# Seven-product (Winograd) form for part of the FFN gate and up projections, with reworked PSUM bank use, SBUF budget and loading of p

A Trainium2 kernel in Tile, reviewed for correctness before it was run.

## The reference

~~~python
import jax, jax.numpy as jnp
from jax import lax
import numpy as np
D_MODEL = 2048
BATCH = 1
SEQ = 256
DEPTH = 1
PLE_DIM = 256
ATTN_HEADS = 8
ATTN_HEAD_DIM = 128
ATTN_BLOCK = 128
MLSTM_HEADS = 4
MLSTM_QK_DIM = 128
MLSTM_V_DIM = 256
MLSTM_CHUNK = 64
CONV_WIDTH = 4
ATTN_WIDTH = ATTN_HEADS * ATTN_HEAD_DIM
MLSTM_QK_WIDTH = MLSTM_HEADS * MLSTM_QK_DIM
MLSTM_WIDTH = MLSTM_HEADS * MLSTM_V_DIM
MIX_WIDTH = ATTN_WIDTH + MLSTM_WIDTH
D_FF = -(-8 * D_MODEL // (3 * 256)) * 256
IN_WIDTHS = (ATTN_WIDTH, ATTN_WIDTH, ATTN_WIDTH, ATTN_HEADS,
             MLSTM_QK_WIDTH, MLSTM_QK_WIDTH, MLSTM_WIDTH, MLSTM_HEADS, MLSTM_HEADS, MLSTM_WIDTH)
IN_COLS = sum(IN_WIDTHS)
EPS = 1e-6
kernel_name = 'fox_mlstm_parallel_hybrid_block'
def rms_norm(u, w):
    uf = u.astype(jnp.float32)
    y = uf * lax.rsqrt(jnp.mean(uf * uf, axis=-1, keepdims=True) + EPS)
    return y.astype(u.dtype) * w
def causal_dwconv(u, w, b):
    K, C = w.shape
    out = lax.conv_general_dilated(u, w[:, None, :], window_strides=(1,), padding=[(K - 1, 0)],
                                   dimension_numbers=('NWC', 'WIO', 'NWC'), feature_group_count=C)
    return out + b
def forgetting_attention(q, k, v, logf):
    B, S, H, d = q.shape
    q = q.transpose(0, 2, 1, 3)
    k = k.transpose(0, 2, 1, 3)
    v = v.transpose(0, 2, 1, 3)
    c = jnp.cumsum(logf, axis=1).transpose(0, 2, 1)
    kpos = jnp.arange(S)
    scale = d ** -0.5
    def block(bi):
        start = bi * ATTN_BLOCK
        qb = lax.dynamic_slice_in_dim(q, start, ATTN_BLOCK, axis=2)
        cb = lax.dynamic_slice_in_dim(c, start, ATTN_BLOCK, axis=2)
        s = jnp.einsum('bhqd,bhkd->bhqk', qb, k).astype(jnp.float32) * scale
        s = s + cb[..., :, None] - c[..., None, :]
        qpos = start + jnp.arange(ATTN_BLOCK)
        s = jnp.where(kpos[None, :] <= qpos[:, None], s, -jnp.inf)
        pr = jax.nn.softmax(s, axis=-1).astype(v.dtype)
        return jnp.einsum('bhqk,bhkd->bhqd', pr, v)
    o = lax.map(block, jnp.arange(S // ATTN_BLOCK))
    return o.transpose(1, 0, 3, 2, 4).reshape(B, S, H * d)
def mlstm_chunkwise(q, k, v, i_pre, logf):
    B, H, S, dk = q.shape
    dv = v.shape[-1]
    L = MLSTM_CHUNK
    NC = S // L
    qc = jnp.moveaxis(q.reshape(B, H, NC, L, dk), 2, 0)
    kc = jnp.moveaxis(k.reshape(B, H, NC, L, dk), 2, 0)
    vc = jnp.moveaxis(v.reshape(B, H, NC, L, dv), 2, 0)
    ic = jnp.moveaxis(i_pre.reshape(B, H, NC, L), 2, 0)
    fc = jnp.moveaxis(logf.reshape(B, H, NC, L), 2, 0)
    causal = jnp.tril(jnp.ones((L, L), dtype=bool))
    def step(carry, xs):
        C, n, m = carry
        qt, kt, vt, it, ft = xs
        b = jnp.cumsum(ft, axis=-1)
        D = b[..., :, None] - b[..., None, :] + it[..., None, :]
        D = jnp.where(causal, D, -jnp.inf)
        inter = b + m[..., None]
        m_t = jnp.maximum(inter, jnp.max(D, axis=-1))
        w_intra = jnp.exp(D - m_t[..., None])
        w_inter = jnp.exp(inter - m_t)
        s_qk = jnp.einsum('bhtd,bhsd->bhts', qt, kt) * w_intra
        num = jnp.einsum('bhts,bhsv->bhtv', s_qk, vt) + w_inter[..., None] * jnp.einsum('bhvd,bhtd->bhtv', C, qt)
        den = jnp.sum(s_qk, axis=-1) + w_inter * jnp.einsum('bhd,bhtd->bht', n, qt)
        h = num / jnp.maximum(jnp.abs(den), jnp.exp(-m_t))[..., None]
        bL = b[..., -1]
        g = bL[..., None] - b + it
        m_new = jnp.maximum(bL + m, jnp.max(g, axis=-1))
        ws = jnp.exp(g - m_new[..., None])
        wc = jnp.exp(bL + m - m_new)
        C_new = wc[..., None, None] * C + jnp.einsum('bhs,bhsv,bhsd->bhvd', ws, vt, kt)
        n_new = wc[..., None] * n + jnp.einsum('bhs,bhsd->bhd', ws, kt)
        return (C_new, n_new, m_new), h
    init = (jnp.zeros((B, H, dv, dk), jnp.float32), jnp.zeros((B, H, dk), jnp.float32), jnp.zeros((B, H), jnp.float32))
    _, hs = lax.scan(step, init, (qc, kc, vc, ic, fc))
    return jnp.moveaxis(hs, 0, 2).reshape(B, H, S, dv)
def setup_inputs(seed: int = 0) -> dict:
    key = jax.random.key(seed)
    ks = jax.random.split(key, 24)
    f32 = jnp.float32
    def nrm(k, shape, scale):
        return jax.random.normal(k, shape, f32) * scale
    def gain(k, shape):
        return 1.0 + 0.01 * jax.random.normal(k, shape, f32)
    return {
        'x': nrm(ks[0], (BATCH, SEQ, D_MODEL), 1.0),
        'p': nrm(ks[1], (DEPTH, BATCH, SEQ, PLE_DIM), 1.0),
        'w_norm_mix': gain(ks[2], (DEPTH, D_MODEL)),
        'w_in': nrm(ks[3], (DEPTH, D_MODEL, IN_COLS), D_MODEL ** -0.5),
        'fox_f_bias': jnp.linspace(1.0, 5.0, ATTN_HEADS, dtype=f32)[None, :] + nrm(ks[4], (DEPTH, ATTN_HEADS), 0.1),
        'q_norm_w': gain(ks[5], (DEPTH, ATTN_HEAD_DIM)),
        'k_norm_w': gain(ks[6], (DEPTH, ATTN_HEAD_DIM)),
        'mlstm_conv_w': nrm(ks[7], (DEPTH, CONV_WIDTH, 2 * MLSTM_QK_WIDTH), CONV_WIDTH ** -0.5),
        'mlstm_conv_b': nrm(ks[8], (DEPTH, 2 * MLSTM_QK_WIDTH), 0.01),
        'mlstm_i_bias': nrm(ks[9], (DEPTH, MLSTM_HEADS), 0.1),
        'mlstm_f_bias': jnp.linspace(3.0, 6.0, MLSTM_HEADS, dtype=f32)[None, :] + nrm(ks[10], (DEPTH, MLSTM_HEADS), 0.1),
        'mlstm_out_norm_w': gain(ks[11], (DEPTH, MLSTM_WIDTH)),
        'w_out': nrm(ks[12], (DEPTH, MIX_WIDTH, D_MODEL), MIX_WIDTH ** -0.5),
        'w_norm_ffn': gain(ks[13], (DEPTH, D_MODEL)),
        'w_ffn_gate': nrm(ks[14], (DEPTH, D_MODEL, D_FF), D_MODEL ** -0.5),
        'w_ffn_up': nrm(ks[15], (DEPTH, D_MODEL, D_FF), D_MODEL ** -0.5),
        'w_ffn_down': nrm(ks[16], (DEPTH, D_FF, D_MODEL), D_FF ** -0.5),
        'w_norm_ple': gain(ks[17], (DEPTH, D_MODEL)),
        'w_ple_gate': nrm(ks[18], (DEPTH, D_MODEL, D_MODEL), D_MODEL ** -0.5),
        'w_ple_proj': nrm(ks[19], (DEPTH, PLE_DIM, D_MODEL), PLE_DIM ** -0.5),
        'w_ple_post_norm': gain(ks[20], (DEPTH, D_MODEL)),
    }
def reference(x, p, w_norm_mix, w_in, fox_f_bias, q_norm_w, k_norm_w, mlstm_conv_w, mlstm_conv_b,
              mlstm_i_bias, mlstm_f_bias, mlstm_out_norm_w, w_out, w_norm_ffn, w_ffn_gate, w_ffn_up,
              w_ffn_down, w_norm_ple, w_ple_gate, w_ple_proj, w_ple_post_norm):
    B, S, _ = x.shape
    f32 = jnp.float32
    split_points = np.cumsum(IN_WIDTHS)[:-1].tolist()
    for i in range(DEPTH):
        h = rms_norm(x, w_norm_mix[i])
        proj = h @ w_in[i]
        aq, ak, av, af, mq, mk, mv, mi, mf, mo = jnp.split(proj, split_points, axis=-1)
        aq = rms_norm(aq.reshape(B, S, ATTN_HEADS, ATTN_HEAD_DIM), q_norm_w[i])
        ak = rms_norm(ak.reshape(B, S, ATTN_HEADS, ATTN_HEAD_DIM), k_norm_w[i])
        av = av.reshape(B, S, ATTN_HEADS, ATTN_HEAD_DIM)
        a_logf = jax.nn.log_sigmoid(af.astype(f32) + fox_f_bias[i].astype(f32))
        attn_out = forgetting_attention(aq, ak, av, a_logf)
        mqk = jax.nn.silu(causal_dwconv(jnp.concatenate([mq, mk], axis=-1), mlstm_conv_w[i], mlstm_conv_b[i]))
        mq, mk = jnp.split(mqk, 2, axis=-1)
        mq = mq.reshape(B, S, MLSTM_HEADS, MLSTM_QK_DIM).transpose(0, 2, 1, 3).astype(f32) * (MLSTM_QK_DIM ** -0.5)
        mk = mk.reshape(B, S, MLSTM_HEADS, MLSTM_QK_DIM).transpose(0, 2, 1, 3).astype(f32)
        mv = mv.reshape(B, S, MLSTM_HEADS, MLSTM_V_DIM).transpose(0, 2, 1, 3).astype(f32)
        m_i = (mi.astype(f32) + mlstm_i_bias[i].astype(f32)).transpose(0, 2, 1)
        m_logf = jax.nn.log_sigmoid(mf.astype(f32) + mlstm_f_bias[i].astype(f32)).transpose(0, 2, 1)
        ht = mlstm_chunkwise(mq, mk, mv, m_i, m_logf)
        ht = rms_norm(ht.transpose(0, 2, 1, 3), jnp.ones((), f32)).reshape(B, S, MLSTM_WIDTH)
        mlstm_out = (ht.astype(x.dtype) * mlstm_out_norm_w[i]) * jax.nn.sigmoid(mo)
        x = x + jnp.concatenate([attn_out, mlstm_out], axis=-1) @ w_out[i]
        h2 = rms_norm(x, w_norm_ffn[i])
        x = x + (jax.nn.silu(h2 @ w_ffn_gate[i]) * (h2 @ w_ffn_up[i])) @ w_ffn_down[i]
        gate = jax.nn.sigmoid(rms_norm(x, w_norm_ple[i]) @ w_ple_gate[i])
        e = rms_norm(p[i] @ w_ple_proj[i], w_ple_post_norm[i])
        x = x + gate * e
    return x
_first_inputs = setup_inputs
def setup_inputs(seed=0):
    import zlib
    import numpy as np
    out = dict(_first_inputs(seed))
    spreads = {}
    factors = {'w_norm_mix': 8.0,
     'q_norm_w': 8.0,
     'k_norm_w': 8.0,
     'mlstm_conv_b': 64.0,
     'mlstm_i_bias': 64.0,
     'mlstm_out_norm_w': 56.984,
     'w_norm_ffn': 31.635,
     'w_norm_ple': 64.0,
     'w_ple_post_norm': 64.0}
    for name, (base, spread) in spreads.items():
        noise = np.random.default_rng([zlib.crc32(name.encode()), seed]).standard_normal(out[name].shape)
        drawn = base * np.exp(spread * noise) if base else spread * noise
        out[name] = __import__('jax').numpy.asarray(drawn.astype(out[name].dtype))
    for name, factor in factors.items():
        out[name] = (out[name] * factor).astype(out[name].dtype)
    return out
_narrow_inputs = setup_inputs
def setup_inputs(seed=0):
    out = dict(_narrow_inputs(seed))
    wider = {'mlstm_conv_b': 5.03,
     'mlstm_out_norm_w': 4.53,
     'w_norm_ffn': 4.36,
     'w_norm_ple': 12.0,
     'w_ple_post_norm': 12.0}
    for name, times in wider.items():
        mean = out[name].mean()
        out[name] = (mean + times * (out[name] - mean)).astype(out[name].dtype)
    return out
_drawn_inputs = setup_inputs
def setup_inputs(seed=0):
    import zlib
    import numpy as np
    out = dict(_drawn_inputs(seed))
    spreads = {}
    factors = {'w_norm_ple': 4.287, 'w_ple_post_norm': 7.599}
    for name, (base, spread) in spreads.items():
        noise = np.random.default_rng([zlib.crc32(name.encode()), seed]).standard_normal(out[name].shape)
        drawn = base * np.exp(spread * noise) if base else spread * noise
        out[name] = __import__('jax').numpy.asarray(drawn.astype(out[name].dtype))
    for name, factor in factors.items():
        out[name] = (out[name] * factor).astype(out[name].dtype)
    return out
~~~

## The kernel before

This version passed the check below.

~~~python
from contextlib import ExitStack, contextmanager
import concourse.bass as bass
import concourse.tile as tile
from concourse import mybir
from concourse.masks import make_identity
F32 = mybir.dt.float32
F32R = mybir.dt.float32r
BF16 = mybir.dt.bfloat16
I32 = mybir.dt.int32
AF = mybir.ActivationFunctionType
ALU = mybir.AluOpType
AX = mybir.AxisListType
P = 128
EPS = 1e-6
NEG = -1e30
def block_kernel(ctx, tc, x, p, w_norm_mix, w_in, fox_f_bias, q_norm_w, k_norm_w, conv_w, conv_b,
                 i_bias, f_bias, out_norm_w, w_out, w_norm_ffn, w_gate, w_up, w_down, w_norm_ple,
                 w_ple_gate, w_ple_proj, w_ple_post, out):
    nc = tc.nc
    x, p, out = x[0], p[0, 0], out[0]
    w_in, w_out, w_gate, w_up, w_down = w_in[0], w_out[0], w_gate[0], w_up[0], w_down[0]
    w_ple_gate, w_ple_proj = w_ple_gate[0], w_ple_proj[0]
    D = x.shape[1]
    DFF = w_gate.shape[1]
    KD = D // P
    const = ctx.enter_context(tc.tile_pool(name="const", bufs=1))
    res = ctx.enter_context(tc.tile_pool(name="res", bufs=1))
    act = ctx.enter_context(tc.tile_pool(name="act", bufs=8))
    wpool = ctx.enter_context(tc.tile_pool(name="wpool", bufs=4))
    quads = ctx.enter_context(tc.tile_pool(name="quads", bufs=1))
    small = ctx.enter_context(tc.tile_pool(name="small", bufs=2))
    dram = ctx.enter_context(tc.tile_pool(name="dram", bufs=2, space=bass.MemoryType.DRAM))
    ps = ctx.enter_context(tc.tile_pool(name="ps", bufs=2, space=bass.MemoryType.PSUM))
    ident = const.tile([P, P], F32, name="ident")
    make_identity(nc, ident)
    zeros = quads.tile([P, 1024], BF16, name="tq")[:, 0:512]
    nc.vector.memset(zeros, 0.0)
    busy = ps.tile([P, 512], F32, name="sc")
    def keep_busy(n):
        for _ in range(n):
            nc.tensor.matmul(busy, zeros[:, 0:P], zeros, start=True, stop=True)
    keep_busy(6)
    xres = res.tile([P, 2, D], F32, name="xres")
    x_v = x.rearrange("(b p) k -> p b k", p=P)
    rows_a = const.tile([16, P], F32, name="rows_a")
    def load_x(c0, c1):
        nc.sync.dma_start(out=xres[:, :, c0:c1], in_=x_v[:, :, c0:c1])
    rows_b = const.tile([82, P], F32, name="rows_b")
    def load_rows_b():
        r0 = 0
        for src in (w_norm_ffn[0], w_norm_ple[0], out_norm_w[0], conv_w[0].rearrange("t c -> (t c)"), conv_b[0],
                    q_norm_w[0], k_norm_w[0]):
            nr = src.shape[0] // P
            nc.sync.dma_start(out=rows_b[r0:r0 + nr, :], in_=src.rearrange("(a c) -> a c", c=P))
            r0 += nr
        for c0, src in ((0, fox_f_bias[0]), (8, f_bias[0]), (12, i_bias[0])):
            nc.sync.dma_start(out=gb[:, c0:c0 + src.shape[0]], in_=src.partition_broadcast(P))
    gb = const.tile([P, 16], F32, name="gb")
    vec_a = const.tile([P, 16], F32, name="vec_a")
    vec_b = const.tile([P, 82], F32, name="vec_b")
    def load_vec(rows, vec, n):
        t = ps.tile([P, 512], F32, name="tr")
        nc.tensor.transpose(t[:, 0:n], rows, ident[0:n, 0:n])
        nc.vector.tensor_copy(vec, t[:, 0:n])
    v_ffn, v_ple, v_on, v_cw, v_cb = 0, 16, 32, 40, 72
    v_q, v_k = 80, 81
    @contextmanager
    def in_order(engines):
        traced = nc.cur_bb.bb.instructions
        start = len(traced)
        yield
        last = {}
        for ins in list(traced[start:]):
            if ins.engine in engines:
                if ins.engine in last:
                    tc.add_manual_dep(ins, last[ins.engine].name,
                                      mybir.DependencyInfo(mybir.DependencyClass.NoSync, mybir.DependencyReason.DATA),
                                      reason="in_order")
                last[ins.engine] = ins
    def rsqrt(y, ss, scale, shape):
        v = small.tile(shape, F32, name="rs_v")
        t = small.tile(shape, F32, name="rs_t")
        nc.vector.tensor_scalar(v, ss, scale, EPS, ALU.mult, ALU.add)
        nc.vector.tensor_scalar(t.bitcast(I32), v.bitcast(I32), 1, None, ALU.logical_shift_right)
        nc.vector.tensor_scalar(y.bitcast(I32), t.bitcast(I32), -1, 0x5f3759df, ALU.mult, ALU.add)
        for _ in range(3):
            nc.vector.tensor_tensor(t, y, y, op=ALU.mult)
            nc.vector.scalar_tensor_tensor(t, v, -0.5, t, op0=ALU.mult, op1=ALU.mult)
            nc.vector.scalar_tensor_tensor(y, t, 1.5, y, op0=ALU.add, op1=ALU.mult)
    def sumsq(dst, src):
        sq = small.tile([P, 512], BF16, name="sq")
        n = src.shape[-1]
        nc.scalar.activation(sq[:, 0:n], src, AF.Square, accum_out=dst)
    def new_act():
        return (act.tile([P, 4, 256], F32R, name="act_h"), act.tile([P, 4, 256], F32R, name="act_l"))
    def split(dst, k, nk, src, scales=None):
        def part(a, k, nk):
            v = a[:, k:k + nk, :]
            return v if len(src.shape) == 3 else v.rearrange("p k (t r) -> p k t r", r=32)
        if scales is None:
            hi, lo = part(dst[0], k, nk), part(dst[1], k, nk)
            nc.scalar.copy(hi, src)
            nc.vector.tensor_tensor(lo, src, hi.bitcast(F32), op=ALU.subtract)
            return
        for j in range(nk):
            nc.scalar.activation(part(dst[0], k + j, 1), src[:, j:j + 1], AF.Copy, scale=scales[j])
        for j in range(nk):
            nc.vector.scalar_tensor_tensor(part(dst[1], k + j, 1), src[:, j:j + 1], scales[j],
                                           part(dst[0], k + j, 1).bitcast(F32), op0=ALU.mult, op1=ALU.subtract)
    bg = []
    class Task:
        def __init__(self, steps, after=()):
            self.steps, self.after, self.done = steps, after, False
            bg.append(self)
        def step(self):
            said = next(self.steps, bg)
            if said is bg:
                self.done = True
                bg.remove(self)
            return said
    def advance(count):
        for t in [t for t in bg if all(a.done for a in t.after)]:
            if count and t.step() is not held:
                count -= 1
    made_by = {}
    def transpose_pair(srcs):
        t = ps.tile([P, 2, 256], F32, name="tr")
        for j in range(2):
            for b in range(2):
                nc.tensor.transpose(t[:, j, b * P:(b + 1) * P], srcs(b, j), ident)
        return t
    def transpose_in(dst, srcs, k0, n, scales=None):
        for j0 in range(0, n, 2):
            if j0:
                yield
            t = transpose_pair(lambda b, j: srcs(b, j0 + j))
            split(dst, k0 + j0, 2, t, scales and scales[j0:j0 + 2])
    held = []
    def transposed(srcs, gap=2):
        while held:
            yield held
        held.append(srcs)
        t = quads.tile([P, 2, 4, 4, 32], F32, name="tq")
        for b in range(2):
            nc.vector.transpose(t[:, b], srcs(b).rearrange("p (k j c) -> p j k c", k=4, j=4))
        yield
        d = dram.tile([4, 32, 2, 4, P], F32, name="swap")
        for i in range(4):
            nc.gpsimd.dma_start(out=d[:, :, :, i, :].rearrange("j c b e -> c b j e"),
                                in_=t[32 * i:32 * i + 32].rearrange("c b j k r -> c b j (k r)"))
        for _ in range(gap):
            yield
        q = quads.tile([P, 8, 4, 32], F32, name="quad")
        nc.gpsimd.dma_start(out=q.rearrange("p t k r -> p (t k r)"), in_=d.rearrange("j c b i e -> (j c) (b i e)"))
        for _ in range(gap):
            yield
        return q.rearrange("p t k r -> p k t r")
    def split_by_blocks(dst, srcs, scales=None, gap=2):
        tv = yield from transposed(srcs, gap)
        for k in range(0, 4, 2):
            split(dst, k, 2, tv[:, k:k + 2], scales and scales[k:k + 2])
            if not k:
                yield
        held.pop()
    def linear(w, acts, c0, n, pieces=None, before=None, load=None, width=2):
        po = [ps.tile([P, 512], F32, name=f"acc{b}") for b in range(2)]
        total = w.shape[0] // P
        if pieces is None:
            step = 1024 // n if n < 512 else 2
            pieces = [(k, min(step, total - k)) for k in range(0, total, step)]
        count = 0
        ready = []
        def fetch(i):
            kt, nk = pieces[i]
            if load is not None:
                load(kt)
            def piece(name, dt):
                return wpool.tile([P, 1024], dt, name=name)[:, 0:nk * n].rearrange("p (k n) -> p k n", k=nk)
            wr, wh, wl = piece("wr", F32), piece("wh", F32R), piece("wl", F32R)
            nc.sync.dma_start(out=wr, in_=w[kt * P:(kt + nk) * P, c0:c0 + n].rearrange("(k p) n -> p k n", p=P))
            nc.scalar.copy(wh, wr)
            nc.vector.tensor_tensor(wl, wr, wh.bitcast(F32), op=ALU.subtract)
            ready.append((wh, wl))
        for i, (kt, nk) in enumerate(pieces):
            if before is None:
                advance(width)
                fetch(i)
            else:
                if i == 0:
                    fetch(0)
                    before(kt)
                if i + 1 < len(pieces):
                    fetch(i + 1)
                if i:
                    before(kt)
            wh, wl = ready[i]
            for j in range(nk):
                ah, al = acts[(kt + j) // 4]
                while id(ah) in made_by and not made_by[id(ah)].done:
                    advance(2)
                kk = (kt + j) % 4
                count += 1
                for b in range(2):
                    s = slice(b * P, (b + 1) * P)
                    nc.tensor.matmul(po[b][:, 0:n], ah[:, kk, s], wh[:, j, :], start=count == 1, stop=False)
                    nc.tensor.matmul(po[b][:, 0:n], ah[:, kk, s], wl[:, j, :], start=False, stop=False)
                    nc.tensor.matmul(po[b][:, 0:n], al[:, kk, s], wh[:, j, :], start=False, stop=count == total)
        return [t[:, 0:n] for t in po]
    with tc.tile_pool(name="mixp", bufs=1) as mp:
        acts_x = [new_act() for _ in range(4)]
        qs_w = const.tile([P, 1], F32, name="qs_w")
        ss_x = const.tile([P, 2, 4], F32, name="ss_x")
        rstd1 = const.tile([P, 2], F32, name="rstd1")
        x_cols = {1: 256, **{k: 256 + k * 128 for k in range(2, KD - 2, 2)}}
        def x_cols_at(kt):
            if kt in x_cols:
                load_x(x_cols[kt], x_cols[kt] + 256)
        x_pairs = iter(range(0, KD, 2))
        def x_pair():
            k = next(x_pairs, None)
            if k is not None:
                for _ in transpose_in(acts_x[k // 4], lambda b, j: xres[:, b, (k + j) * P:(k + j + 1) * P], k % 4, 2,
                                      [vec_a[:, k + j:k + j + 1] for j in range(2)]):
                    pass
        def x_piece(kt):
            x_pair()
            if kt == 0:
                keep_busy(3)
            if kt >= 4:
                x_square()
        squares = iter([(c, b) for c in range(4) for b in range(2)])
        def x_square():
            c, b = next(squares)
            sumsq(ss_x[:, b, c:c + 1], xres[:, b, c * 512:(c + 1) * 512])
        def x_stats():
            x_square()
            x_square()
            ssr = small.tile([P, 2], F32, name="ssr")
            nc.vector.tensor_reduce(ssr, ss_x, axis=AX.X, op=ALU.add)
            rsqrt(rstd1, ssr, 1.0 / D, [P, 2])
        tasks = {}
        def params():
            load_rows_b()
            yield
            yield
            load_vec(rows_b, vec_b, 82)
            nc.vector.tensor_scalar(qs_w, vec_b[:, v_q:v_q + 1], float(P) ** -0.5, None, ALU.mult)
        def quad(name, bufs):
            return mp.tile([P, 4, 256], F32, name=name, bufs=bufs)
        def qk_norm(s, dT, vec):
            ss = small.tile([P, 2, 4], F32, name="ss_qk")
            rr = small.tile([P, 2, 4], F32, name="r_qk")
            for b in range(2):
                sq = small.tile([P, 512], F32, name="sqf", bufs=1)
                nc.scalar.activation(sq, s[:, b, :], AF.Square)
                nc.vector.tensor_reduce(ss[:, b, :], sq.rearrange("p (h d) -> p h d", d=P), axis=AX.X, op=ALU.add)
                yield
            rsqrt(rr, ss, 1.0 / P, [P, 2, 4])
            for b in range(2):
                yield
                sv = s[:, b, :].rearrange("p (h d) -> p h d", d=P)
                nc.vector.tensor_tensor(sv, sv, rr[:, b, :].unsqueeze(2).broadcast_to([P, 4, P]), op=ALU.mult)
            yield
            tv = yield from transposed(lambda b: s[:, b, :])
            nc.scalar.activation(dT.rearrange("p k (t r) -> p k t r", r=32), tv, AF.Copy, scale=vec)
            held.pop()
        def qk_proj(c0, which, before=None):
            first = [(0, 1), (1, 1)] + [(k, 2) for k in range(2, KD, 2)]
            if before is None:
                po = linear(w_in, acts_x, c0, 512)
            else:
                with in_order((mybir.EngineType.PE, mybir.EngineType.Activation, mybir.EngineType.DVE)):
                    load_x(0, 256)
                    nc.scalar.dma_start(out=rows_a, in_=w_norm_mix[0].rearrange("(a c) -> a c", c=P))
                    load_vec(rows_a, vec_a, 16)
                    po = linear(w_in, acts_x, c0, 512, before=before, load=x_cols_at, pieces=first)
                    x_stats()
                tasks["params"] = Task(params())
            s = quad("qs", 2).rearrange("p (b k) t -> p b (k t)", b=2)
            for b in range(2):
                nc.scalar.activation(s[:, b, :], po[b], AF.Copy, scale=rstd1[:, b:b + 1])
            dT = quad("qkT", 4)
            return dT, Task(qk_norm(s, dT, qs_w if which == "q" else vec_b[:, v_k:v_k + 1]), [tasks["params"]])
        q0 = qk_proj(0, "q", x_piece)
        k0 = qk_proj(1024, "k")
        sA = mp.tile([P, 2, 1032], F32, name="m8", bufs=3)
        sB = mp.tile([P, 2, 1032], F32, name="sB")
        for c in range(3):
            po = linear(w_in, acts_x, 3072 + c * 344, 344)
            for b in range(2):
                nc.scalar.activation(sA[:, b, c * 344:(c + 1) * 344], po[b], AF.Copy, scale=rstd1[:, b:b + 1])
        u = mp.tile([P, 8, 259], F32, name="m8", bufs=3)
        cv = mp.tile([P, 8, 256], F32, name="m8", bufs=3)
        nc.gpsimd.memset(u[:, :, 0:3], 0.0)
        def conv(j0):
            tv = yield from transposed(lambda b: sA[:, b, 8 + j0 * P:8 + (j0 + 4) * P])
            nc.scalar.copy(u[:, j0:j0 + 4, 3:259].rearrange("p k (t r) -> p k t r", r=32), tv)
            held.pop()
            for ch in range(j0, j0 + 4):
                for tap in range(4):
                    yield
                    if tap == 0:
                        nc.vector.tensor_scalar(cv[:, ch, :], u[:, ch, 0:256], vec_b[:, v_cw + ch:v_cw + ch + 1],
                                                vec_b[:, v_cb + ch:v_cb + ch + 1], ALU.mult, ALU.add)
                    else:
                        k = v_cw + tap * 8 + ch
                        nc.vector.scalar_tensor_tensor(cv[:, ch, :], u[:, ch, tap:tap + 256], vec_b[:, k:k + 1],
                                                       cv[:, ch, :], op0=ALU.mult, op1=ALU.add)
            yield
            nc.scalar.activation(u[:, j0:j0 + 4, 0:256], cv[:, j0:j0 + 4, :], AF.Sigmoid)
            yield
            nc.vector.scalar_tensor_tensor(cv[:, j0:j0 + 4, :], u[:, j0:j0 + 4, 0:256],
                                           float(P) ** -0.5 if j0 < 4 else 1.0, cv[:, j0:j0 + 4, :],
                                           op0=ALU.mult, op1=ALU.mult)
        convs = [Task(conv(j0), [tasks["params"]]) for j0 in (0, 4)]
        for c in range(3):
            po = linear(w_in, acts_x, 4104 + c * 344, 344)
            for b in range(2):
                nc.scalar.activation(sB[:, b, c * 344:(c + 1) * 344], po[b], AF.Copy, scale=rstd1[:, b:b + 1])
        ones = mp.tile([P, P], F32, name="ones")
        Ut = mp.tile([P, P], F32, name="Ut")
        Uc = mp.tile([P, P], F32, name="Uc")
        Un = mp.tile([P, P], F32, name="Un")
        Ch = mp.tile([P, P], F32, name="Ch")
        sel = mp.tile([P, 12], F32R, name="sel")
        identb = mp.tile([P, P], BF16, name="identb")
        maskb2 = mp.tile([P, 2, P], BF16, name="maskb")
        nc.gpsimd.memset(ones, 1.0)
        nc.gpsimd.affine_select(out=Ut, in_=ones, compare_op=ALU.is_ge, fill=0.0, base=0, pattern=[[1, P]],
                                channel_multiplier=-1)
        nc.gpsimd.memset(Ch, -1.0)
        nc.gpsimd.affine_select(out=Ch, in_=Ch, compare_op=ALU.is_ge, fill=0.0, base=63, pattern=[[0, P]],
                                channel_multiplier=-1)
        nc.gpsimd.tensor_tensor(out=Uc, in0=Ut, in1=Ch, op=ALU.add)
        nc.gpsimd.tensor_tensor(out=Un, in0=Ut, in1=ones, op=ALU.subtract)
        nc.gpsimd.memset(maskb2, 0.0)
        for b in range(2):
            nc.gpsimd.affine_select(out=maskb2[:, b, :], in_=maskb2[:, b, :], compare_op=ALU.is_ge, fill=NEG, base=0,
                                    pattern=[[-1, P]], channel_multiplier=1)
        make_identity(nc, identb)
        sel0 = mp.tile([P, 12], F32, name="sel0")
        nc.gpsimd.memset(sel0, 0.0)
        for base in (0, -32):
            nc.gpsimd.affine_select(out=sel0, in_=sel0, compare_op=ALU.not_equal, fill=1.0, base=base,
                                    pattern=[[-1, 12]], channel_multiplier=1)
        nc.gpsimd.tensor_copy(sel, sel0)
        z, iz, za, zs, zt, nl = (mp.tile([P, 2, 12], F32, name=n) for n in ("z", "iz", "za", "zs", "zt", "nl"))
        R = mp.tile([P, 384], F32R, name="R")
        ncT = mp.tile([P, 2, 4], F32, name="ncT")
        nBT = mp.tile([P, 2, 4], F32, name="nBT")
        nc.gpsimd.memset(iz, 0.0)
        nc.gpsimd.memset(R.bitcast(F32), 0.0)
        def gates():
            for b in range(2):
                nc.vector.tensor_tensor(z[:, b, 0:8], sA[:, b, 0:8], gb[:, 0:8], op=ALU.add)
                nc.vector.tensor_tensor(z[:, b, 8:12], sB[:, b, 1028:1032], gb[:, 8:12], op=ALU.add)
                nc.vector.tensor_tensor(iz[:, b, 8:12], sB[:, b, 1024:1028], gb[:, 12:16], op=ALU.add)
            nc.vector.scalar_tensor_tensor(za, z, -1.0, z, op0=ALU.mult, op1=ALU.max)
            nc.scalar.activation(za, za, AF.Exp, scale=-1.0)
            yield
            nc.vector.tensor_scalar(zt, za, 2.0, None, ALU.add)
            nc.vector.reciprocal(zt, zt)
            nc.vector.tensor_tensor(zs, za, zt, op=ALU.mult)
            nc.vector.tensor_tensor(za, zs, zs, op=ALU.mult)
            nc.vector.tensor_scalar(zt, za, 1.0 / 15, None, ALU.mult)
            yield
            for d in (13, 11, 9, 7, 5, 3):
                nc.vector.scalar_tensor_tensor(zt, zt, 1.0 / d, za, op0=ALU.add, op1=ALU.mult)
            nc.vector.scalar_tensor_tensor(zs, zt, 1.0, zs, op0=ALU.add, op1=ALU.mult)
            nc.vector.tensor_scalar(zt, z, -1.0, 0.0, ALU.mult, ALU.max)
            nc.vector.scalar_tensor_tensor(nl, zs, 2.0, zt, op0=ALU.mult, op1=ALU.add)
            yield
            pr = ps.tile([P, 512], F32, name="tr")
            for c0, terms in ((0, ((nl, 0, Uc), (iz, 0, ident))),
                              (128, ((nl, 0, Un), (nl, 1, Ch), (iz, 0, ident))),
                              (256, ((nl, 1, Uc), (iz, 1, ident)))):
                for i, (a, b, m) in enumerate(terms):
                    nc.tensor.matmul(pr[0:12, c0:c0 + P], a[:, b, :], m, start=i == 0, stop=i == len(terms) - 1)
            nc.scalar.copy(R[0:12, :], pr[0:12, 0:384])
            nc.vector.tensor_tensor(R[32:44, :], pr[0:12, 0:384], R[0:12, :].bitcast(F32), op=ALU.subtract)
            yield
            pt = ps.tile([P, 512], F32, name="tr")
            for b in range(2):
                nc.tensor.matmul(pt[:, b * 4:b * 4 + 4], Uc, nl[:, b, 8:12], start=True, stop=True)
            nc.tensor.matmul(pt[:, 8:12], Ut, nl[:, 0, 8:12], start=True, stop=True)
            nc.tensor.matmul(pt[:, 12:16], ones, nl[:, 0, 8:12], start=True, stop=False)
            nc.tensor.matmul(pt[:, 12:16], Ut, nl[:, 1, 8:12], start=False, stop=True)
            nc.vector.tensor_copy(ncT, pt[:, 0:8].rearrange("p (b h) -> p b h", b=2))
            nc.vector.tensor_copy(nBT, pt[:, 8:16].rearrange("p (b h) -> p b h", b=2))
        gates_done = Task(gates())
        NK = (P, 2 * P)
        def keys(t, b):
            return t[:, 0:P] if b == 0 else t[:, P:3 * P]
        def bias_mm(t, h):
            nc.tensor.matmul(t[:, 0:3 * P], sel[:, h:h + 1].broadcast_to([P, P]), R, start=True, stop=False)
        def mask_mm(t):
            nc.tensor.matmul(t.rearrange("p (a c) -> p a c", c=P)[:, 0:3:2, :], identb, maskb2, start=False, stop=True)
        def transpose_probs(src):
            t = ps.tile([P, 512], F32, name="tr")
            nc.tensor.transpose(t[:, 0:128], src[:, 0, 0:P], ident)
            nc.tensor.transpose(t[:, 128:256], src[:, 1, 0:P], ident)
            nc.tensor.transpose(t[:, 256:384], src[:, 1, P:2 * P], ident)
            d = mp.tile([P, 384], F32, name="probT", bufs=2)
            nc.scalar.copy(d, t[:, 0:384])
            return d
        ssh = mp.tile([P, 2, 4], F32, name="ssh")
        rh = mp.tile([P, 2, 4], F32, name="rh")
        def mlstm(h):
            pD = ps.tile([P, 512], F32, name="sc")
            bias_mm(pD, 8 + h)
            mask_mm(pD)
            pS = ps.tile([P, 512], F32, name="sc")
            for b in range(2):
                nc.tensor.matmul(keys(pS, b), cv[:, h, b * P:(b + 1) * P], cv[:, 4 + h, 0:NK[b]], start=True, stop=True)
            mx = small.tile([P, 2], F32, name="mx")
            eb = small.tile([P, 2], F32, name="eb")
            em = small.tile([P, 2], F32, name="em")
            den = small.tile([P, 2], F32, name="den")
            for b in range(2):
                nc.vector.tensor_reduce(mx[:, b:b + 1], keys(pD, b), axis=AX.X, op=ALU.max)
            nc.vector.tensor_tensor(mx, mx, ncT[:, :, h], op=ALU.subtract)
            nc.vector.scalar_tensor_tensor(mx, nBT[:, :, h], -1.0, mx, op0=ALU.mult, op1=ALU.max)
            nc.vector.scalar_tensor_tensor(eb, ncT[:, :, h], -1.0, mx, op0=ALU.mult, op1=ALU.subtract)
            nc.scalar.activation(em, mx, AF.Exp, scale=-1.0)
            W = mp.tile([P, 2, 256], F32, name="prob", bufs=2)
            for b in range(2):
                nc.scalar.activation(W[:, b, 0:NK[b]], keys(pD, b), AF.Exp, bias=eb[:, b:b + 1])
                nc.vector.scalar_tensor_tensor(W[:, b, 0:NK[b]], keys(pS, b), 1.0, W[:, b, 0:NK[b]],
                                               op0=ALU.mult, op1=ALU.mult, accum_out=den[:, b:b + 1])
            nc.vector.scalar_tensor_tensor(den, den, -1.0, den, op0=ALU.mult, op1=ALU.max)
            nc.vector.tensor_tensor(den, den, em, op=ALU.max)
            nc.vector.reciprocal(den, den)
            yield
            WT = transpose_probs(W)
            yield
            ph = ps.tile([P, 2, 256], F32, name="tr")
            vs = slice(h * 256, (h + 1) * 256)
            nc.tensor.matmul(ph[:, 0, :], WT[:, 0:128], sB[:, 0, vs], start=True, stop=True)
            nc.tensor.matmul(ph[:, 1, :], WT[:, 128:256], sB[:, 0, vs], start=True, stop=False)
            nc.tensor.matmul(ph[:, 1, :], WT[:, 256:384], sB[:, 1, vs], start=False, stop=True)
            for b in range(2):
                nc.scalar.activation(hm[:, b, vs], ph[:, b, :], AF.Copy, scale=den[:, b:b + 1])
                sumsq(ssh[:, b, h:h + 1], hm[:, b, vs])
        hm = mp.tile([P, 2, 1024], F32, name="m8", bufs=3)
        def hm_norm():
            rsqrt(rh, ssh, 1.0 / 256, [P, 2, 4])
            yield
        heads = [Task(mlstm(h), [gates_done] + convs) for h in range(4)]
        hm_done = Task(hm_norm(), heads)
        acts_m = [None] * 4
        def attn(h, qT, kT, v):
            t = ps.tile([P, 512], F32, name="sc")
            bias_mm(t, h)
            for b in range(2):
                nc.tensor.matmul(keys(t, b), qT[:, h % 4, b * P:(b + 1) * P], kT[:, h % 4, 0:NK[b]], start=False, stop=False)
            mask_mm(t)
            nm = small.tile([P, 2], F32, name="nm")
            rsum = small.tile([P, 2], F32, name="rsum")
            pb = mp.tile([P, 2, 256], F32, name="prob", bufs=2)
            for b in range(2):
                nc.vector.tensor_reduce(nm[:, b:b + 1], keys(t, b), axis=AX.X, op=ALU.max, negate=True)
                nc.scalar.activation(pb[:, b, 0:NK[b]], keys(t, b), AF.Exp, bias=nm[:, b:b + 1],
                                     accum_out=rsum[:, b:b + 1])
            nc.vector.reciprocal(rsum, rsum)
            for b in range(2):
                nc.vector.tensor_scalar(pb[:, b, 0:NK[b]], pb[:, b, 0:NK[b]], rsum[:, b:b + 1], None, ALU.mult)
            yield
            pT = transpose_probs(pb)
            yield
            o = ps.tile([P, 1, 256], F32, name="tr")
            vs = slice((h % 4) * P, (h % 4 + 1) * P)
            nc.tensor.matmul(o[:, 0, :], v[:, 0, vs], pT[:, 0:256], start=True, stop=False)
            nc.tensor.matmul(o[:, 0, 128:256], v[:, 1, vs], pT[:, 256:384], start=False, stop=True)
            split(acts_m[h // 4], h % 4, 1, o)
        for half in range(2):
            (qT, q_done), (kT, k_done) = (qk_proj(512, "q"), qk_proj(1536, "k")) if half else (q0, k0)
            po = linear(w_in, acts_x, 2048 + half * 512, 512)
            v = mp.tile([P, 2, 512], F32, name="v", bufs=2)
            for b in range(2):
                nc.scalar.activation(v[:, b, :], po[b], AF.Copy, scale=rstd1[:, b:b + 1])
            acts_m[half] = new_act()
            for h in range(4):
                made_by[id(acts_m[half][0])] = Task(attn(half * 4 + h, qT, kT, v), [q_done, k_done, gates_done])
        sg = mp.tile([P, 2, 1024], F32, name="m8", bufs=3)
        def gated(c, po):
            for b in range(2):
                nc.scalar.activation(sg[:, b, c * 512:(c + 1) * 512], po[b], AF.Sigmoid, scale=rstd1[:, b:b + 1])
            for b in range(2):
                for h in (2 * c, 2 * c + 1):
                    vs = slice(h * 256, (h + 1) * 256)
                    nc.vector.scalar_tensor_tensor(sg[:, b, vs], hm[:, b, vs], rh[:, b, h:h + 1], sg[:, b, vs],
                                                   op0=ALU.mult, op1=ALU.mult)
            yield
            scales = [vec_b[:, v_on + c * 4 + j:v_on + c * 4 + j + 1] for j in range(4)]
            if c == 0:
                yield from split_by_blocks(acts_m[2], lambda b: sg[:, b, 0:512], scales)
            else:
                yield from transpose_in(acts_m[3], lambda b, j: sg[:, b, 512 + j * P:512 + (j + 1) * P], 0, 4, scales)
        for c in range(2):
            po = linear(w_in, acts_x, 5136 + c * 512, 512)
            acts_m[2 + c] = new_act()
            made_by[id(acts_m[2 + c][0])] = Task(gated(c, po), [hm_done])
        def residual(w, acts, voff, name, pieces=None):
            ss = const.tile([P, 2, 4], F32, name="ss_" + name)
            rstd = const.tile([P, 2], F32, name="rstd_" + name)
            def after(c, dst):
                scales = [vec_b[:, voff + c * 4 + j:voff + c * 4 + j + 1] for j in range(4)]
                if c == 3 and name == "ple":
                    yield from transpose_in(dst, lambda b, j: xres[:, b, c * 512 + j * P:c * 512 + (j + 1) * P], 0, 4, scales)
                else:
                    yield from split_by_blocks(dst, lambda b: xres[:, b, c * 512:(c + 1) * 512], scales, 1 if c == 3 else 2)
                for b in range(2):
                    sumsq(ss[:, b, c:c + 1], xres[:, b, c * 512:(c + 1) * 512])
                if c == 3:
                    ssr = small.tile([P, 2], F32, name="ssr")
                    nc.vector.tensor_reduce(ssr, ss, axis=AX.X, op=ALU.add)
                    rsqrt(rstd, ssr, 1.0 / D, [P, 2])
            nxt = []
            for c in range(4):
                cs = slice(c * 512, (c + 1) * 512)
                po = linear(w, acts, c * 512, 512, pieces=pieces, width=1 if pieces else 2)
                for b in range(2):
                    nc.vector.tensor_tensor(xres[:, b, cs], po[b], xres[:, b, cs], op=ALU.add)
                nxt.append(new_act())
                made_by[id(nxt[c][0])] = Task(after(c, nxt[c]))
            return nxt, rstd
        acts_h, rstd2 = residual(w_out, acts_m, v_ffn, "ffn")
    NG = DFF // 512
    with tc.tile_pool(name="ffnp", bufs=1) as fp:
        acts_g = []
        def after_up(dst, gg):
            yield from split_by_blocks(dst, lambda b: gg[b])
        for c in range(NG):
            pg = linear(w_gate, acts_h, c * 512, 512, width=1)
            gg = [None, None]
            for b in range(2):
                gg[b] = fp.tile([P, 512], F32, name=f"gg{b}", bufs=2)
                r = rstd2[:, b:b + 1]
                nc.scalar.activation(gg[b], pg[b], AF.Sigmoid, scale=r)
                nc.vector.scalar_tensor_tensor(gg[b], pg[b], r, gg[b], op0=ALU.mult, op1=ALU.mult)
            pu = linear(w_up, acts_h, c * 512, 512, width=1)
            for b in range(2):
                nc.vector.scalar_tensor_tensor(gg[b], pu[b], rstd2[:, b:b + 1], gg[b], op0=ALU.mult, op1=ALU.mult)
            if c < 4:
                acts_g.append(new_act())
            else:
                acts_g.append((fp.tile([P, 4, 256], F32R, name=f"gh{c}"), fp.tile([P, 4, 256], F32R, name=f"gl{c}")))
            made_by[id(acts_g[c][0])] = Task(after_up(acts_g[c], gg))
        p_sb = fp.tile([P, 512], F32, name="gg0", bufs=2).rearrange("p (b k) -> p b k", b=2)
        nc.sync.dma_start(out=p_sb, in_=p.rearrange("(b p) k -> p b k", p=P))
        acts_p = (fp.tile([P, 2, 256], F32R, name="ph"), fp.tile([P, 2, 256], F32R, name="pl"))
        for _ in transpose_in(acts_p, lambda b, j: p_sb[:, b, j * P:(j + 1) * P], 0, 2):
            pass
        e = []
        def e_norm():
            ss_e = const.tile([P, 2, 4], F32, name="ss_e")
            rstd_e = const.tile([P, 2], F32, name="rstd_e")
            for c in range(4):
                for b in range(2):
                    sumsq(ss_e[:, b, c:c + 1], e[c][:, b, :])
                yield
            ssr = small.tile([P, 2], F32, name="ssr")
            nc.vector.tensor_reduce(ssr, ss_e, axis=AX.X, op=ALU.add)
            rsqrt(rstd_e, ssr, 1.0 / D, [P, 2])
            for c in range(4):
                cs = slice(c * 512, (c + 1) * 512)
                wpost = fp.tile([P, 512], F32, name="wpost")
                nc.sync.dma_start(out=wpost, in_=w_ple_post[0, cs].partition_broadcast(P))
                for b in range(2):
                    yield
                    nc.vector.scalar_tensor_tensor(e[c][:, b, :], e[c][:, b, :], rstd_e[:, b:b + 1], wpost,
                                                   op0=ALU.mult, op1=ALU.mult)
        def e_chunks():
            for c in range(4):
                po = linear(w_ple_proj, [acts_p], c * 512, 512)
                e.append(act.tile([P, 2, 512], F32, name="act_h"))
                for b in range(2):
                    nc.scalar.copy(e[c][:, b, :], po[b])
            Task(e_norm())
        order = [(k, 2) for k in list(range(16, 4 * NG, 2)) + list(range(0, 16, 2))]
        acts_h3, rstd3 = residual(w_down, acts_g, v_ple, "ple", pieces=order)
        e_chunks()
        out_v = out.rearrange("(b p) n -> p b n", p=P)
        for c0, n in ((0, 512), (512, 512), (1024, 512), (1536, 256), (1792, 256)):
            cs = slice(c0, c0 + n)
            po = linear(w_ple_gate, acts_h3, c0, n)
            for b in range(2):
                g = fp.tile([P, 512], F32, name=f"gg{b}", bufs=2)[:, 0:n]
                nc.scalar.activation(g, po[b], AF.Sigmoid, scale=rstd3[:, b:b + 1])
                nc.vector.tensor_tensor(g, g, e[c0 // 512][:, b, c0 % 512:c0 % 512 + n], op=ALU.mult)
                nc.vector.tensor_tensor(g, g, xres[:, b, cs], op=ALU.add)
                (nc.scalar if b else nc.sync).dma_start(out=out_v[:, b, cs], in_=g)
_INS = ['x', 'p', 'w_norm_mix', 'w_in', 'fox_f_bias', 'q_norm_w', 'k_norm_w', 'mlstm_conv_w', 'mlstm_conv_b',
        'mlstm_i_bias', 'mlstm_f_bias', 'mlstm_out_norm_w', 'w_out', 'w_norm_ffn', 'w_ffn_gate', 'w_ffn_up',
        'w_ffn_down', 'w_norm_ple', 'w_ple_gate', 'w_ple_proj', 'w_ple_post_norm']
_OUTS = [((1, 256, 2048), 'float32')]
def kernel(**inputs):
    import numpy as _np
    import concourse.bacc as _bacc
    import concourse.tile as _tile
    from concourse import mybir as _mybir
    from concourse.bass_utils import run_bass_kernel_spmd as _run
    nc = _bacc.Bacc("TRN2", target_bir_lowering=False, num_devices=1, dynamic_dma_scratch_size=2048)
    arrays, args = {}, []
    for name in _INS:
        a = _np.ascontiguousarray(inputs[name])
        arrays[f"in_{name}_dram"] = a
        args.append(nc.dram_tensor(f"in_{name}_dram", a.shape, _mybir.dt.from_np(a.dtype), kind="ExternalInput").ap())
    for i, (shape, dtype) in enumerate(_OUTS):
        dt = _mybir.dt.from_np(_np.dtype(dtype))
        args.append(nc.dram_tensor(f"out_{i}_dram", shape, dt, kind="ExternalOutput").ap())
    with _tile.TileContext(nc) as tc, ExitStack() as ctx:
        block_kernel(ctx, tc, *args)
    r = _run(nc, [arrays], core_ids=[0])
    return r.results[0]["out_0_dram"]
~~~

## The change

The FFN gate and up projections become one pass per 512-column chunk. For two of the eight pairs of contraction tiles, the 2×2 block product (two token blocks, two K tiles, gate and up) is done with Winograd's seven products instead of eight, which saves TensorE work. Activation combinations are built once in background tasks and weight combinations per chunk, both split into float32r high and low parts, and the products accumulate in eight PSUM banks whose roles swap on alternate chunks. SBUF for the new tiles comes from sharing tags, moving `sqf` into the mix pool and loading `p` in a background task.

~~~diff
--- before.py
+++ after.py
@@ -161,8 +161,19 @@
             split(dst, k, 2, tv[:, k:k + 2], scales and scales[k:k + 2])
             if not k:
                 yield
         held.pop()
+    def load_piece(w, kt, nk, c0, n):
+        wr = wpool.tile([P, 1024], F32, name="wr")[:, 0:nk * n].rearrange("p (k n) -> p k n", k=nk)
+        nc.sync.dma_start(out=wr, in_=w[kt * P:(kt + nk) * P, c0:c0 + n].rearrange("(k p) n -> p k n", p=P))
+        return wr
+    def halves(wr):
+        k, n = wr.shape[1:]
+        wh, wl = (wpool.tile([P, 1024], F32R, name=name)[:, 0:k * n].rearrange("p (k n) -> p k n", k=k)
+                  for name in ("wh", "wl"))
+        nc.scalar.copy(wh, wr)
+        nc.vector.tensor_tensor(wl, wr, wh.bitcast(F32), op=ALU.subtract)
+        return wh, wl
     def linear(w, acts, c0, n, pieces=None, before=None, load=None, width=2):
         po = [ps.tile([P, 512], F32, name=f"acc{b}") for b in range(2)]
         total = w.shape[0] // P
         if pieces is None:
@@ -173,15 +184,9 @@
         def fetch(i):
             kt, nk = pieces[i]
             if load is not None:
                 load(kt)
-            def piece(name, dt):
-                return wpool.tile([P, 1024], dt, name=name)[:, 0:nk * n].rearrange("p (k n) -> p k n", k=nk)
-            wr, wh, wl = piece("wr", F32), piece("wh", F32R), piece("wl", F32R)
-            nc.sync.dma_start(out=wr, in_=w[kt * P:(kt + nk) * P, c0:c0 + n].rearrange("(k p) n -> p k n", p=P))
-            nc.scalar.copy(wh, wr)
-            nc.vector.tensor_tensor(wl, wr, wh.bitcast(F32), op=ALU.subtract)
-            ready.append((wh, wl))
+            ready.append(halves(load_piece(w, kt, nk, c0, n)))
         for i, (kt, nk) in enumerate(pieces):
             if before is None:
                 advance(width)
                 fetch(i)
@@ -250,9 +255,9 @@
         def qk_norm(s, dT, vec):
             ss = small.tile([P, 2, 4], F32, name="ss_qk")
             rr = small.tile([P, 2, 4], F32, name="r_qk")
             for b in range(2):
-                sq = small.tile([P, 512], F32, name="sqf", bufs=1)
+                sq = mp.tile([P, 512], F32, name="sqf")
                 nc.scalar.activation(sq, s[:, b, :], AF.Square)
                 nc.vector.tensor_reduce(ss[:, b, :], sq.rearrange("p (h d) -> p h d", d=P), axis=AX.X, op=ALU.add)
                 yield
             rsqrt(rr, ss, 1.0 / P, [P, 2, 4])
@@ -529,29 +534,136 @@
     with tc.tile_pool(name="ffnp", bufs=1) as fp:
         acts_g = []
         def after_up(dst, gg):
             yield from split_by_blocks(dst, lambda b: gg[b])
+        seven = (1, 2)
+        first_order, later_order = (0, 3, 4, 1, 5, 2, 6, 7), (0, 3, 1, 4, 5, 2, 6, 7)
+        forms = {}
+        def make_forms(p):
+            while held:
+                yield held
+            held.append(p)
+            h, l = acts_h[p // 2]
+            k = 2 * (p % 2)
+            fa = quads.tile([P, 2, 2, P], F32, name="tq")
+            fh = fp.tile([P, 4, P], F32R, name=f"fh{p}")
+            fl = fp.tile([P, 4, P], F32R, name=f"fl{p}")
+            nc.vector.tensor_tensor(fa.rearrange("p k b t -> p k (b t)"), h[:, k:k + 2, :].bitcast(F32),
+                                    l[:, k:k + 2, :].bitcast(F32), op=ALU.add)
+            yield
+            f = quads.tile([P, 4, P], F32, name="quad")
+            a11, a12, a21, a22 = fa[:, 0, 0], fa[:, 1, 0], fa[:, 0, 1], fa[:, 1, 1]
+            nc.vector.scalar_tensor_tensor(f[:, 0], a21, -1.0, a22, op0=ALU.mult, op1=ALU.subtract)
+            nc.vector.scalar_tensor_tensor(f[:, 1], f[:, 0], -1.0, a11, op0=ALU.mult, op1=ALU.subtract)
+            nc.vector.tensor_tensor(f[:, 2], a11, a21, op=ALU.subtract)
+            nc.vector.tensor_tensor(f[:, 3], a12, f[:, 1], op=ALU.subtract)
+            yield
+            nc.scalar.copy(fh, f)
+            nc.vector.tensor_tensor(fl, f, fh.bitcast(F32), op=ALU.subtract)
+            forms[p] = {"P1": (h[:, k, 0:P], l[:, k, 0:P]), "P2": (h[:, k + 1, 0:P], l[:, k + 1, 0:P]),
+                        "P4": (h[:, k + 1, P:2 * P], l[:, k + 1, P:2 * P]),
+                        **{n: (fh[:, i], fl[:, i]) for i, n in enumerate(("P5", "P6", "P7", "P3"))}}
+            held.pop()
+            yield
+        def plain_unit(c, p, acts):
+            w2 = [halves(load_piece(w, 2 * p, 2, c * 512, 512)) for w in (w_gate, w_up)]
+            out = []
+            for j in range(2):
+                h, l = acts
+                k = 2 * (p % 2) + j
+                for b in range(2):
+                    t = slice(b * P, (b + 1) * P)
+                    for i in range(2):
+                        out.append((("P2", "P3", "P4", "P8")[2 * b + i], (h[:, k, t], l[:, k, t]),
+                                    (w2[i][0][:, j, :], w2[i][1][:, j, :])))
+            return out
+        def seven_unit(c, p):
+            ra, rb = (load_piece(w, 2 * p, 2, c * 512, 512) for w in (w_gate, w_up))
+            t12 = fp.tile([P, 2, 512], F32, name="wt", bufs=2)
+            nc.vector.tensor_tensor(t12[:, 0], ra[:, 0], rb[:, 0], op=ALU.subtract)
+            nc.vector.tensor_tensor(t12[:, 1], t12[:, 0], rb[:, 1], op=ALU.add)
+            t34 = fp.tile([P, 2, 512], F32, name="wt", bufs=2)
+            nc.vector.tensor_tensor(t34[:, 0], t12[:, 1], ra[:, 0], op=ALU.subtract)
+            nc.vector.tensor_tensor(t34[:, 1], ra[:, 1], t12[:, 1], op=ALU.subtract)
+            ah, al = halves(ra)
+            h12, l12 = halves(t12)
+            bh, bl = halves(rb[:, 1:2])
+            h34, l34 = halves(t34)
+            right = {"P1": (ah[:, 0], al[:, 0]), "P6": (h12[:, 1], l12[:, 1]), "P5": (h12[:, 0], l12[:, 0]),
+                     "P2": (ah[:, 1], al[:, 1]), "P7": (h34[:, 0], l34[:, 0]), "P4": (h34[:, 1], l34[:, 1]),
+                     "P3": (bh[:, 0], bl[:, 0])}
+            return [(n, forms[p][n], v) for n, v in right.items()]
+        def gate_up(c):
+            own, shared = (("acc0", "acc1"), ("tr", "sc"))[::1 - 2 * (c % 2)]
+            tags = {"P1": own[0], "P6": own[0], "P7": own[1], "P5": own[1],
+                    "P2": shared[0], "P3": shared[1], "P4": shared[0], "P8": shared[1]}
+            order = first_order if c == 0 else later_order
+            left = {"P1": len(seven), "P6": len(seven), "P7": len(seven), "P5": len(seven), "P8": 16 - 2 * len(seven),
+                    **{n: 16 - len(seven) for n in ("P2", "P3", "P4")}}
+            bank, t1, qr, su = {}, None, None, None
+            for p in order:
+                advance(1)
+                if p in seven:
+                    while p not in forms:
+                        advance(1)
+                    unit = seven_unit(c, p)
+                else:
+                    h = acts_h[p // 2]
+                    unit = plain_unit(c, p, h)
+                    while id(h[0]) in made_by and not made_by[id(h[0])].done:
+                        advance(2)
+                advance(1)
+                for n, (lh, ll), (rh, rl) in unit:
+                    first = n not in bank
+                    if first:
+                        bank[n] = ps.tile([P, 512], F32, name=tags[n])
+                    left[n] -= 1
+                    nc.tensor.matmul(bank[n], lh, rh, start=first, stop=False)
+                    nc.tensor.matmul(bank[n], lh, rl, start=False, stop=False)
+                    nc.tensor.matmul(bank[n], ll, rh, start=False, stop=left[n] == 0)
+                if su is None and left["P1"] == 0:
+                    while held:
+                        advance(1)
+                    t1 = fp.tile([P, 512], F32, name="sg", bufs=2)
+                    nc.scalar.copy(t1, bank["P1"])
+                    qr = quads.tile([P, 2, 512], F32, name="quad")
+                    nc.vector.tensor_tensor(qr[:, 0], bank["P6"], t1, op=ALU.add)
+                    nc.vector.tensor_tensor(qr[:, 1], bank["P7"], qr[:, 0], op=ALU.add)
+                    su = quads.tile([P, 2, 512], F32, name="tq")
+                    for i in range(2):
+                        nc.vector.tensor_tensor(su[:, i], bank["P5"], qr[:, i], op=ALU.add)
+            gg = [fp.tile([P, 512], F32, name=f"gg{b}") for b in range(2)]
+            nc.vector.tensor_tensor(gg[0], bank["P2"], t1, op=ALU.add)
+            nc.vector.tensor_tensor(gg[1], bank["P4"], qr[:, 1], op=ALU.add)
+            nc.vector.tensor_tensor(su[:, 0], bank["P3"], su[:, 0], op=ALU.add)
+            nc.vector.tensor_tensor(su[:, 1], bank["P8"], su[:, 1], op=ALU.add)
+            for b in range(2):
+                r = rstd2[:, b:b + 1]
+                sg = fp.tile([P, 512], F32, name="sg", bufs=2)
+                nc.scalar.activation(sg, gg[b], AF.Sigmoid, scale=r)
+                nc.vector.scalar_tensor_tensor(gg[b], gg[b], r, sg, op0=ALU.mult, op1=ALU.mult)
+                nc.vector.scalar_tensor_tensor(gg[b], su[:, b], r, gg[b], op0=ALU.mult, op1=ALU.mult)
+            return gg
         for c in range(NG):
-            pg = linear(w_gate, acts_h, c * 512, 512, width=1)
-            gg = [None, None]
-            for b in range(2):
-                gg[b] = fp.tile([P, 512], F32, name=f"gg{b}", bufs=2)
-                r = rstd2[:, b:b + 1]
-                nc.scalar.activation(gg[b], pg[b], AF.Sigmoid, scale=r)
-                nc.vector.scalar_tensor_tensor(gg[b], pg[b], r, gg[b], op0=ALU.mult, op1=ALU.mult)
-            pu = linear(w_up, acts_h, c * 512, 512, width=1)
-            for b in range(2):
-                nc.vector.scalar_tensor_tensor(gg[b], pu[b], rstd2[:, b:b + 1], gg[b], op0=ALU.mult, op1=ALU.mult)
+            if c == 0:
+                for kp in seven:
+                    Task(make_forms(kp), [made_by[id(acts_h[kp // 2][0])]])
+            gg = gate_up(c)
             if c < 4:
                 acts_g.append(new_act())
             else:
                 acts_g.append((fp.tile([P, 4, 256], F32R, name=f"gh{c}"), fp.tile([P, 4, 256], F32R, name=f"gl{c}")))
             made_by[id(acts_g[c][0])] = Task(after_up(acts_g[c], gg))
-        p_sb = fp.tile([P, 512], F32, name="gg0", bufs=2).rearrange("p (b k) -> p b k", b=2)
-        nc.sync.dma_start(out=p_sb, in_=p.rearrange("(b p) k -> p b k", p=P))
-        acts_p = (fp.tile([P, 2, 256], F32R, name="ph"), fp.tile([P, 2, 256], F32R, name="pl"))
-        for _ in transpose_in(acts_p, lambda b, j: p_sb[:, b, j * P:(j + 1) * P], 0, 2):
-            pass
+        acts_p = [fp.tile([P, 2, 256], F32R, name="wt", bufs=2) for _ in range(2)]
+        def load_p():
+            yield
+            yield
+            p_sb = fp.tile([P, 512], F32, name="gg0").rearrange("p (b k) -> p b k", b=2)
+            nc.sync.dma_start(out=p_sb, in_=p.rearrange("(b p) k -> p b k", p=P))
+            for _ in range(6):
+                yield
+            yield from transpose_in(acts_p, lambda b, j: p_sb[:, b, j * P:(j + 1) * P], 0, 2)
+        made_by[id(acts_p[0])] = Task(load_p())
         e = []
         def e_norm():
             ss_e = const.tile([P, 2, 4], F32, name="ss_e")
             rstd_e = const.tile([P, 2], F32, name="rstd_e")
@@ -563,9 +675,9 @@
             nc.vector.tensor_reduce(ssr, ss_e, axis=AX.X, op=ALU.add)
             rsqrt(rstd_e, ssr, 1.0 / D, [P, 2])
             for c in range(4):
                 cs = slice(c * 512, (c + 1) * 512)
-                wpost = fp.tile([P, 512], F32, name="wpost")
+                wpost = fp.tile([P, 512], F32, name="sg", bufs=2)
                 nc.sync.dma_start(out=wpost, in_=w_ple_post[0, cs].partition_broadcast(P))
                 for b in range(2):
                     yield
                     nc.vector.scalar_tensor_tensor(e[c][:, b, :], e[c][:, b, :], rstd_e[:, b:b + 1], wpost,
@@ -584,9 +696,9 @@
         for c0, n in ((0, 512), (512, 512), (1024, 512), (1536, 256), (1792, 256)):
             cs = slice(c0, c0 + n)
             po = linear(w_ple_gate, acts_h3, c0, n)
             for b in range(2):
-                g = fp.tile([P, 512], F32, name=f"gg{b}", bufs=2)[:, 0:n]
+                g = fp.tile([P, 512], F32, name=f"gg{b}")[:, 0:n]
                 nc.scalar.activation(g, po[b], AF.Sigmoid, scale=rstd3[:, b:b + 1])
                 nc.vector.tensor_tensor(g, g, e[c0 // 512][:, b, c0 % 512:c0 % 512 + n], op=ALU.mult)
                 nc.vector.tensor_tensor(g, g, xres[:, b, cs], op=ALU.add)
                 (nc.scalar if b else nc.sync).dma_start(out=out_v[:, b, cs], in_=g)
~~~

## The check

The check is the build for the chip, then a run in the instruction-level simulator with its race detector on. The run must end, and the outputs must be finite and agree with the reference within bounds. The ways it can end:

A. it passes
B. a data race: two accesses to the same memory (SBUF, PSUM or DRAM) that nothing orders, a PSUM bank conflict among them
C. a semaphore race: a wait that different increments can meet, or an increment or clear that is not ordered with a wait and can change what the wait sees
D. deadlock or hang: instructions wait on each other for ever, whether the build finds the cycle, the simulator stops, or the run times out
E. NaN or inf turns up in an output or on the way
F. wrong values: finite, but they differ from the reference by more than the check allows
G. a read of memory that was never written or still holds another tile's data, or an access out of bounds
H. the build refuses the kernel: no space, an operand or instruction that the hardware rules do not allow, or a check of the builder such as low-precision accumulation
I. the chip stops the program with an error

## The review, before the run

**Algebra.** With rows as token blocks and columns as K tiles, `f[:,0]` is -(a21+a22), `f[:,1]` is S2, `f[:,2]` is S3 and `f[:,3]` is S4.
- On the weight side `t12` holds -T1 and T2. `t34` holds T3 (= T2-B11 = B22-B12) and -T4.
- P5 is a product of two negated factors, so its sign is right. P4 comes out negated, and `gg[1] = P4 + qr[1]` adds it, as U6 = U3-P4 requires.
- `su[:,0]` = P1+P6+P5+P3 and `su[:,1]` = P1+P6+P7+P5, to which P8 adds the plain part.
- Plain units map (b, gate/up) to P2, P3, P4, P8, matching those four outputs.

**Accumulation counts.** Six plain pairs give 12 K tiles and two seven pairs add one product each. So P2, P3 and P4 get 14, P8 gets 12, and P1, P5, P6, P7 get 2. `left` holds these numbers, so `start` and `stop` each fire once per bank.

**PSUM.** Four tags of two buffers fill the eight banks, and each group has its own bank.
- P1/P6 and P7/P5 use `own`; P2/P4 and P3/P8 use `shared`.
- `own` is evacuated at position 5. The next chunk's `shared` is that same pair of tags, and its `own` waits only for the previous chunk's final sums. There is no cycle.
- Each DVE sum has one PSUM input.
- Chunk 10 leaves `acc*` free for `w_down`, and `tr` free for the transpose of p.

**Single-buffer `tq` and `quad`.** This is the place that deserves the least trust. `su` and `qr` are allocated after `while held: advance(1)`, but `held` is not taken, and they stay live through positions 6 and 7. A task that started `transposed` there would wait for `su`. If that task were `after(3)`, which makes `acts_h[3]` for p=6,7, the kernel would deadlock. The step counts decide it.
- In `w_out`, each earlier `after` needs 7 steps and gets 8 in the following chunk. Only `after(3)` is left at c=0, and gap=1 makes it 5 steps.
- At c=0, positions 0–1 give four steps. Position 2 finishes `after(3)` and starts `make_forms(1)`. Position 3 runs `make_forms(1)` through to its end. Positions 4–5 run all four steps of `make_forms(2)`. `bg` is empty before `su` is allocated.
- For c≥1 only `after_up(c-1)` exists. Its 7 steps end at position 3, before the combination at position 5.

**Other slots.**
- `seven_unit` needs exactly four `wh` and four `wl` slots. Earlier units free theirs without depending on it.
- `sg` has two slots: `t1` is last read by the `gg[0]` sum, before the second sigmoid tile needs its slot.
- `gg{b}` with one buffer is read by `after_up` at the next chunk's start and rewritten at that chunk's end.
- `acts_p` takes the two `wt` slots after the last `t12`/`t34`, and no later tile uses that tag.

**Loading p.** `after_up(10)` takes 7 steps and `load_p` 9, so 16 of the 22 advances in the first `w_down` chunk. `p_sb` reuses `gg0` after its transposes were traced. The `made_by` key matches `acts_p[0]`. `load_p` closes over the outer `p`; the loop variables named `p` are local to other functions.

**e_norm.** `e[0]` is scaled by step 7, and the first `w_ple_gate` chunk gives 8 steps.

**SBUF per partition.** The persistent pools take about 144,320 bytes.
- The mix pool with `sqf` is 80,800, total 225,120, the same as before.
- The FFN pool is 14×4096 for `gh`/`gl`, 8192 for forms, 8192 for `wt`, 4096 for `sg` and 4096 for `gg`: 81,920, total 226,240.
- 224 KiB less the 2048-byte DMA scratch is 227,328, so it fits with about 1 KiB spare.

**Initialisation and dtypes.** `fa`, `f`, `t12`, `t34`, `qr` and `su` are fully written before use. Every float32r matmul operand that the change adds is written as F32R by ACT or DVE.

**Numerics.** High/low splitting is kept on every form. Winograd sums add a factor of about 1.7 to an error near 2^-23, in one stage only.

Chances: A 88%, B 1%, C 1%, D 4%, E 0.5%, F 2.5%, G 1%, H 1.5%, I 0.5%.
Forecast: A

## The result

The version passed the check. It also gave the right result on a Trainium2 chip.

## Which parts matter

Each of these was run through the same check:

- the change without its part at lines 533 to 543 (from `for c in range(NG):`) of the kernel before: was refused by the build ("AssertionError: In a pool, same tags must have the same bufs, align_bytes and offset, but bufs 1 != 2 or align_bytes 32 != 32 or offset None != None for gg0 /   line 191, in linear: advance(width) /   line 123, in advance: if count and t.step() is not held:")
- the change without its part at lines 549 to 553 (from `p_sb = fp.tile([P, 512], F32, name="gg0", bufs=2).rearrange("p (b k) -`) of the kernel before: was refused by the build ("AssertionError: In a pool, same tags must have the same bufs, align_bytes and offset, but bufs 2 != 1 or align_bytes 32 != 32 or offset None != None for gg0 /   line 720, in kernel: block_kernel(ctx, tc, *args) /   line 656, in block_kernel: p_sb = fp.tile([P, 512], F32, name="gg0", bufs=2).rearrange("p (b k) -> p b k", b=2)")
- the change without its part at lines 567 to 588 (from `wpost = fp.tile([P, 512], F32, name="wpost")`) of the kernel before: was refused by the build ("AssertionError: In a pool, same tags must have the same bufs, align_bytes and offset, but bufs 2 != 1 or align_bytes 32 != 32 or offset None != None for gg0 /   line 725, in kernel: block_kernel(ctx, tc, *args) /   line 700, in block_kernel: g = fp.tile([P, 512], F32, name=f"gg{b}", bufs=2)[:, 0:n]")

## Why

The kernel passed the check and gave the right result on the chip. Apart from the three builds described below, what follows is read from the code.

**Algebra.** With tokens as rows, K tiles as columns and gate and up as right-hand columns, the forms are -S1, S2, S3 and S4. `t12` holds -T1 and T2, and `t34` holds T3 and -T4. The two minus signs in P5 cancel. P4 comes out negated, so `nc.vector.tensor_tensor(gg[1], bank["P4"], qr[:, 1], op=ALU.add)` gives U3-P4. A subtract there would give finite but wrong gate values for token block 1 (not run).

**Accumulation groups.** Six plain pairs give 12 K tiles and two seven-product pairs add one product each. `left` therefore starts at 14 for P2, P3 and P4, 12 for P8, and 2 for P1, P5, P6 and P7. The first product of each name opens its own bank with `start=first`, and the last closes it with `left[n] == 0`. Each VectorE sum over a bank has one PSUM operand. The Trainium skill's PSUM page says that a second one would be read as zeros without an error.

**PSUM slots.** Four tags of two buffers hold eight names, two per tag. If P5 also used `own[0]`, three banks would share two slots. P5's first matmul would come before the copy of P1 in code order, and it would wait for a slot that only that later copy or the sums after it release. In strict code order that is a cycle; whether the scheduler would escape it by moving later matmuls ahead was not run. No background task inside `gate_up` takes a PSUM tile. `after` for "ffn" and `after_up` both go through `split_by_blocks`, and `make_forms` uses SBUF only.

**`tq` and `quad`, one buffer each.** At c=0, `after(3)` needs five steps. It ends at the first advance of position 2, counting from 0. `make_forms(1)` ends in position 3 and `make_forms(2)` in position 5, before the sums that write `qr` and `su`. For c≥1, the seven steps of `after_up` end in position 3, and the sums again follow position 5.

Suppose `after(3)` were still unstarted there. `su` would be written first, the transpose of `after(3)` would come next, and the last read of `su` would stand at the chunk's end. The transpose would wait for `su`, while the last reads of `su` follow sums over P3 and P8, whose last matmuls need `acts_h[3]` (not run).

**`wh` and `wl`.** `seven_unit` makes exactly four of each from four slots. A fifth would wait for matmuls that stand after it in code (not run).

**Single-buffer `gg` and space.** `after_up(c-1)` transposes `gg` at the first advance of chunk c, and chunk c rewrites it only at its end. The FFN pool comes to 81,920 bytes on top of 144,320 persistent bytes, 226,240 of about 227,200. Leaving the 2,048-byte `sqf` in `small` would give 228,288, which is about 1,100 too many (not run).

**What the runs with a part left out show.** All three stop at one builder assertion: the tiles tagged `gg0` must all be declared with the same `bufs`. The old gate/up loop, the old `p_sb` and the old output tile `g` each declare 2 where the rest declares 1. These runs decide that the declarations must move together. They say nothing about the seven products, the step counts or the tag swap.

No run shows how large the numeric margin is, or whether the new form is faster.

## On a chip

The result states a right answer on a Trainium2 chip, so for that run the answer is known. A simulator pass alone would leave the chip's own timing untried; what the code offers there is one bank per accumulation group and one PSUM operand per VectorE sum, a limit that the Trainium skill's PSUM page states.

## The review in hindsight

The forecast was right. The deciding step was the count of background steps against positions, which ends in "`bg` is empty before `su` is allocated". It closes the one place where `held` is tested but not taken, and it follows from the yields in `transposed`, `split_by_blocks` and `make_forms`, the two `advance(1)` calls per position, and the extra `advance(1)` under `while p not in forms` at position 3 of chunk 0. The sign check of P4 and P5 and the per-name counts closed the sign and count errors on the wrong-value path, though not the rounding error, and the byte sums closed the space question.

Two steps were thinner. "There is no cycle" for the PSUM tags was stated without checking that no background task takes `tr` while a chunk holds both of its slots. The test `c == 3 and name == "ple"` closes it for chunk 0, because the "ffn" tail takes the other branch; for later chunks `after_up` goes through `split_by_blocks`, which takes no PSUM tile.

The "factor of about 1.7 to an error near 2^-23" was given without a derivation. The pass shows only that the error stayed within the bounds.

## What to carry to other kernels

When a change sets a shared tag to a different buffer count, search for every tile of that tag. The builder refused all three mixtures of old and new `bufs` for `gg0`. When products are regrouped over PSUM, check for two open groups in one bank and for VectorE sums with two PSUM operands; the Trainium skill's PSUM page says that a second group's start flag in the same bank and quadrant makes the first group lose its partial sum, and that a second PSUM operand is read as zeros, both without an error.
